# A change to a kernel

A Trainium2 kernel in Tile for eight cores. Each change is traced through the code before it is run; then its result is given, and at the end why.

## The inputs

From the reference program:

~~~python
D_MODEL = 1024
BATCH = 1
SEQ = 2048
DEPTH = 1
CHUNK = 64
N_MIXERS = 4
EXPAND = 2
D_INNER = EXPAND * D_MODEL
EPS = 1e-6
CONV_K = 31
FOX_HEAD_DIM = 128
FOX_HEADS = D_INNER // FOX_HEAD_DIM
QUERY_BLOCK = 128
GLA_HEADS = 4
GLA_KEY_DIM = D_INNER // 2
GLA_DK = GLA_KEY_DIM // GLA_HEADS
GLA_DV = D_INNER // GLA_HEADS
GLA_GATE_RANK = 16
GLA_GATE_NORM = 16.0
LRU_CONV_K = 4
LRU_BLOCKS = 16
LRU_BLOCK_W = D_INNER // LRU_BLOCKS
LRU_C = 8.0
kernel_name = "hybrid_interleaved_conv_fox_gla_rglru"
_drawn_inputs = setup_float32
def setup_float32(seed: int = 0) -> dict:
    key = jax.random.key(0)
    ks = iter(jax.random.split(key, 40))
    f32 = jnp.float32
    def nrm(shape, scale):
        return jax.random.normal(next(ks), shape, f32) * scale
    def gain(shape):
        return 1.0 + nrm(shape, 0.01)
    n0, n1, n2, n3 = _count(0), _count(1), _count(2), _count(3)
    E, D = D_INNER, D_MODEL
    a0 = jax.random.uniform(next(ks), (n3, E), f32, 0.9, 0.999)
    s = a0 ** (1.0 / LRU_C)
    lam = jnp.log(s) - jnp.log1p(-s)
    return {
        "x": nrm((BATCH, SEQ, D), 1.0),
        "norm_g": gain((DEPTH, D)),
        "final_g": gain((D,)),
        "conv_w_in": nrm((n0, D, 3 * E), D ** -0.5),
        "conv_w_dw": nrm((n0, CONV_K, E), CONV_K ** -0.5),
        "conv_b_dw": nrm((n0, E), 0.02),
        "conv_ln_g": gain((n0, E)),
        "conv_ln_b": nrm((n0, E), 0.02),
        "conv_w_out": nrm((n0, E, D), E ** -0.5),
        "fox_w_in": nrm((n1, D, 4 * E + FOX_HEADS), D ** -0.5),
        "fox_b_f": 2.0 + nrm((n1, FOX_HEADS), 0.5),
        "fox_w_out": nrm((n1, E, D), E ** -0.5),
        "gla_w_in": nrm((n2, D, 2 * GLA_KEY_DIM + 2 * E), D ** -0.5),
        "gla_w_g1": nrm((n2, D, GLA_GATE_RANK), D ** -0.5),
        "gla_w_g2": nrm((n2, GLA_GATE_RANK, GLA_KEY_DIM), GLA_GATE_RANK ** -0.5),
        "gla_b_g": nrm((n2, GLA_KEY_DIM), 0.02),
        "gla_gn_g": gain((n2, GLA_DV)),
        "gla_w_out": nrm((n2, E, D), E ** -0.5),
        "lru_w_in": nrm((n3, D, 2 * E), D ** -0.5),
        "lru_w_conv": nrm((n3, LRU_CONV_K, E), LRU_CONV_K ** -0.5),
        "lru_b_conv": nrm((n3, E), 0.02),
        "lru_w_a": nrm((n3, LRU_BLOCKS, LRU_BLOCK_W, LRU_BLOCK_W), LRU_BLOCK_W ** -0.5),
        "lru_b_a": nrm((n3, E), 0.02),
        "lru_w_x": nrm((n3, LRU_BLOCKS, LRU_BLOCK_W, LRU_BLOCK_W), LRU_BLOCK_W ** -0.5),
        "lru_b_x": nrm((n3, E), 0.02),
        "lru_lam": lam,
        "lru_w_out": nrm((n3, E, D), E ** -0.5),
    }
def setup_float32(seed=0):
    import zlib
    import numpy as np
    out = dict(_drawn_inputs(seed))
    spreads = {}
    factors = {'norm_g': 24.663,
     'final_g': 200.0,
     'conv_b_dw': 46.43,
     'conv_ln_g': 200.0,
     'conv_ln_b': 129.333}
    for name, (base, spread) in spreads.items():
        noise = np.random.default_rng([zlib.crc32(name.encode()), seed]).standard_normal(out[name].shape)
        drawn = base * np.exp(spread * noise) if base else spread * noise
        out[name] = __import__('jax').numpy.asarray(drawn.astype(out[name].dtype))
    for name, factor in factors.items():
        out[name] = (out[name] * factor).astype(out[name].dtype)
    return out
def setup_inputs():
    return {k: jnp.asarray(v).astype(jnp.bfloat16) for k, v in setup_float32(0).items()}
~~~

## The kernel

This version passes the check below.

~~~python
import concourse.bass as bass
import concourse.tile as tile
from concourse import mybir
from concourse.libnrt import ArmIdentity, CoreAddress, get_dma_mask_from_physical
from concourse.masks import make_identity
from concourse.replica_groups import logical_to_physical_core_id
F32 = mybir.dt.float32
BF16 = mybir.dt.bfloat16
ALU = mybir.AluOpType
ACT = mybir.ActivationFunctionType
GROUPS = [list(range(8))]
D = 1024
E = 2048
K = 31
EPS = 1e-6
def input_shard_spec():
    all8 = ("core_a", "core_b", "hbm")
    return {
        "conv_w_dw": (None, None, all8),
        "conv_b_dw": (None, all8),
    }
def kernel(tc: tile.TileContext, ins: dict, outs: list) -> None:
    nc = tc.nc
    x, w_in, w_out = ins["x"], ins["conv_w_in"], ins["conv_w_out"]
    w_dw, b_dw = ins["conv_w_dw"], ins["conv_b_dw"]
    out = outs[0]
    pid = nc.sync.partition_id()
    def after(dma, inst, why):
        tc.add_manual_dep(
            dma.ins, inst.ins.name,
            mybir.DependencyInfo(mybir.DependencyClass.Sync, mybir.DependencyReason.DATA), reason=why,
        )
    with (
        tc.tile_pool(name="const", bufs=1) as cp,
        tc.tile_pool(name="work", bufs=2) as wp,
        tc.tile_pool(name="ps_ab", bufs=3, space=bass.MemoryType.PSUM) as ps_ab,
        tc.tile_pool(name="ps_co", bufs=3, space=bass.MemoryType.PSUM) as ps_co,
        tc.tile_pool(name="ps_m", bufs=2, space=bass.MemoryType.PSUM) as ps_m,
    ):
        xo = cp.tile([128, 2, D], BF16, name="xo")
        for h in range(2):
            nc.sync.dma_start(out=xo[:, h, :], in_=x[0, bass.ds(pid * 128 + h * 1024, 128), :])
        gbr = cp.tile([32, 128], BF16, name="gbr")
        gnr = cp.tile([8, 128], BF16, name="gnr")
        nc.scalar.dma_start(out=gnr[:], in_=ins["norm_g"][0].rearrange("(a p) -> a p", p=128))
        w_in_k = w_in[0].rearrange("(k p) n -> p k n", p=128)
        w_out_k = w_out[0].rearrange("(k p) n -> p k n", p=128)
        wg = cp.tile([128, 8, E], BF16, name="wg")
        wab = cp.tile([128, 8, 2, 256], BF16, name="wab", tag="wab")
        wo = cp.tile([128, 16, D], BF16, name="wo")
        def load_wab(g):
            return nc.sync.dma_start(out=wab[:, :, g, :], in_=w_in_k[:, :, bass.ds(pid * 256 + g * E, 256)])
        def load_wg(lo, hi):
            return nc.sync.dma_start(out=wg[:, :, lo:hi], in_=w_in_k[:, :, 2 * E + lo : 2 * E + hi])
        load_wg(0, 256)
        load_wab(1)
        load_wg(256, 512)
        order = tc.manual_schedule(engines={mybir.EngineType.PE, mybir.EngineType.Pool})
        order.__enter__()
        head = tc.manual_schedule(engines={mybir.EngineType.DVE, mybir.EngineType.Activation})
        head.__enter__()
        mhalf = cp.tile([128, 1], F32, name="mhalf")
        nc.vector.memset(mhalf[:], -0.5)
        zw = wp.tile([128, 512], BF16, name="zw", tag="v")
        nc.vector.memset(zw[:], 0.0)
        ident = cp.tile([128, 128], BF16, name="ident")
        make_identity(nc, ident[:])
        tri = wp.tile([128, 128], BF16, name="tri", tag="t1", bufs=4)
        nc.gpsimd.memset(tri[:], 0.5)
        nc.gpsimd.affine_select(
            out=tri[:], in_=tri[:], compare_op=ALU.is_ge, fill=0.0, base=0, pattern=[[1, 128]], channel_multiplier=-1
        )
        onesb = cp.tile([128, 128], BF16, name="onesb")
        nc.vector.memset(onesb[:], 1.0)
        V = cp.tile([128, 64], BF16, name="V")
        nc.vector.memset(V[:], 0.0)
        warm = cp.tile([128, 1], F32, name="warm")
        nc.scalar.activation(warm[:], mhalf[:], ACT.Silu)
        wdw = cp.tile([32, 256], BF16, name="wdw")
        nc.scalar.dma_start(out=wdw[0:K, :], in_=w_dw[0])
        pw = ps_ab.tile([128, 512], F32, name="pw", tag="ab")
        def keep_warm(n):
            for i in range(n):
                nc.tensor.matmul(pw[:], lhsT=zw[:, 0:128], rhs=zw[:], start=True, stop=True)
        keep_warm(13)
        W = cp.tile([128, 2, 64, 128], BF16, name="W")
        def zero_w(eng, i):
            return eng.memset(W[:, i // 4, (i % 4) * 16 : (i % 4) * 16 + 16, :].bitcast(F32), 0.0)
        for i in range(4):
            zero_w(nc.gpsimd, i)
        big = cp.tile([128, 4, 64], BF16, name="bigp")
        idq = ident[:].rearrange("p (c j) -> p c j", c=4)
        nc.vector.tensor_copy(big[:, :, 2:34], idq)
        nc.vector.tensor_copy(big[:, :, 34:64], idq[:, :, 0:30])
        nc.vector.tensor_copy(big[:, :, 0:2], idq[:, :, 30:32])
        pm = cp.tile([128, 32, 4, 32], BF16, name="pm", tag="vT")
        ba = big[:]
        nc.vector.tensor_copy(pm[:], bass.AP(ba.tensor, ba.offset + 1, [ba.ap[0], (1, 32), (64, 4), (1, 32)]))
        for i in range(4, 5):
            zero_w(nc.vector, i)
        def rstd_of(ms, add, tag):
            r = wp.tile([128, 1], F32, name="rs_" + tag, tag="rs_" + tag)
            ms2 = wp.tile([128, 1], F32, name="ms_" + tag, tag="ms_" + tag)
            nc.vector.tensor_scalar(ms2[:], ms, add, None, ALU.add)
            nc.gpsimd.tensor_tensor(out=r[:], in0=ms2[:], in1=mhalf[:], op=ALU.pow)
            return r
        def w_taps(blk):
            pes = []
            for q16 in range(2):
                pe = ps_co.tile([128, 16, 32], F32, name="pe", tag="co")
                pes.append(pe)
                for qq in range(16):
                    q = q16 * 16 + qq
                    nc.tensor.matmul(
                        pe[:, qq, :], lhsT=pm[:, 31 - q].rearrange("p c j -> p (c j)"),
                        rhs=V[:, blk * 32 : blk * 32 + 32], start=True, stop=True,
                    )
            return pes
        def w_fill(blk, pes):
            Em = wp.tile([128, 2, 32, 32], BF16, name="Em", tag="Em", bufs=1)
            for q16 in range(2):
                qs = slice(q16 * 16, q16 * 16 + 16)
                for m in range(2):
                    nc.vector.tensor_tensor(
                        out=Em[:, m, :, qs],
                        in0=pes[q16][:].rearrange("p q j -> p j q"),
                        in1=mask[:, m, qs].unsqueeze(1).to_broadcast([128, 32, 16]),
                        op=ALU.mult,
                    )
            for cg in range(4):
                ps = slice(cg * 32, cg * 32 + 32)
                dst = W[ps, :, blk * 32 : blk * 32 + 32, cg * 32 : cg * 32 + 32]
                if cg < 3:
                    nc.vector.tensor_copy(dst, Em[ps])
                else:
                    nc.scalar.activation(dst, Em[ps], ACT.Copy)
        pgb = ps_m.tile([128, 8], BF16, name="pgb", tag="m")
        nc.tensor.transpose(pgb[:], gnr[:], ident[0:8, 0:8])
        gb = cp.tile([128, 40], F32, name="gb")
        hno = cp.tile([128, 2, 2, 8, 64], BF16, name="hno")
        hnb = [cp.tile([128, 2, 8, 512], BF16, name=f"hnb{h}", tag=f"hna{h}") for h in range(2)]
        hna = [[hnb[h][:, c] for c in range(2)] for h in range(2)]
        ya = [[cp.tile([128, 8, 128], BF16, name=f"ya{h}{b}") for b in range(2)] for h in range(2)]
        ys = [[cp.tile([128, 8, 128], BF16, name=f"ys{h}{b}", tag=f"ys{h}{b}") for b in range(2)] for h in range(2)]
        early = tc.collective(
            replica_groups=GROUPS,
            shared_outs=[t[:] for t in hnb] + [t[:] for p in ya for t in p],
            sems=8,
        )
        cc = early.__enter__()
        def send(i, dst, src, **pattern):
            inc = cc.remote_dma_broadcast_einops(dst, src, remote_sem=cc.sems[i], **pattern)
            cc.wait_inc(cc.sems[i], inc, acquire=[dst])
        rx = []
        def row_sums(h):
            sq = wp.tile([128, D], BF16, name="sq", tag="sq", bufs=1)
            ss = wp.tile([128, 2], F32, name="ss", tag="ss")
            nc.scalar.activation(
                sq[:, 0:512], xo[:, h, 0:512], ACT.Square, scale=1.0 / 32.0, accum_out=ss[:, 0:1]
            )
            nc.vector.scalar_tensor_tensor(
                sq[:, 512:1024], xo[:, h, 512:1024], 1.0 / D, xo[:, h, 512:1024], ALU.mult, ALU.mult,
                accum_out=ss[:, 1:2],
            )
            nc.vector.tensor_scalar(ss[:, 1:2], ss[:, 1:2], EPS, None, ALU.add)
            return ss
        ss0 = row_sums(0)
        rx.append(rstd_of(ss0[:, 0:1], ss0[:, 1:2], "x"))
        ss1 = row_sums(1)
        nc.vector.tensor_copy(gb[:, 32:40], pgb[:])
        nc.scalar.dma_start(out=gbr[0:16, :], in_=ins["conv_ln_g"][0].rearrange("(a p) -> a p", p=128))
        nc.scalar.dma_start(out=gbr[16:32, :], in_=ins["conv_ln_b"][0].rearrange("(a p) -> a p", p=128))
        bbc = cp.tile([128, 256], BF16, name="bbc")
        nc.scalar.dma_start(out=bbc[:], in_=b_dw[0:1, :].to_broadcast([128, 256]))
        pts = []
        sg = cp.tile([128, 2, 2, 8, 128], BF16, name="sg")
        def gate(cb, hs):
            pg = ps_m.tile([128, 2, 128], F32, name="pg", tag="m")
            n = len(hs)
            for k in range(8):
                nc.tensor.matmul(
                    pg[:, 0:n, :], lhsT=wg[:, k, cb * 128 : cb * 128 + 128],
                    rhs=hno[:, hs[0] : hs[0] + n, :, k, :], start=(k == 0), stop=(k == 7),
                )
            nc.scalar.activation(sg[:, hs[0] : hs[0] + n, cb % 2, cb // 2, :], pg[:, 0:n, :], ACT.Silu)
        def scale_rows(h):
            hn = wp.tile([128, D], BF16, name="hn", tag="hn")
            nc.vector.tensor_scalar(hn[:], xo[:, h, :], rx[h][:], None, ALU.mult)
            pt = ps_m.tile([128, 8, 128], BF16, name="pt", tag="m")
            pts.append(pt)
            for k in range(8):
                nc.tensor.transpose(pt[:, k, :], hn[:, k * 128 : (k + 1) * 128], ident[:])
        def share_rows(h):
            for c in range(2):
                cp_hn = nc.vector.tensor_tensor(
                    out=hno[:, h, c], in0=pts[h][:, :, c * 64 : c * 64 + 64],
                    in1=gb[:, 32:40].unsqueeze(2).to_broadcast([128, 8, 64]), op=ALU.mult,
                )
                send(h * 2 + c, hna[h][c], hno[:, h, c].rearrange("p k t -> p (k t)"), repeat="R p f -> S p R f")
                if h == 0 and c == 0:
                    after(load_wab(0), cp_hn, "first gather first")
        keep_warm(4)
        scale_rows(0)
        rx.append(rstd_of(ss1[:, 0:1], ss1[:, 1:2], "x"))
        keep_warm(5)
        share_rows(0)
        for cb in range(2):
            gate(cb, [0])
        scale_rows(1)
        mask = cp.tile([128, 2, 32], BF16, name="mask")
        for cg in range(4):
            ps = slice(cg * 32, cg * 32 + 32)
            nc.vector.tensor_copy(
                V[cg * 32 : cg * 32 + K, :].rearrange("k (b j) -> k b j", b=2),
                wdw[0:K, :].rearrange("k (b c j) -> k b c j", b=2, c=4)[:, :, cg, :],
            )
            nc.vector.tensor_copy(mask[ps, 0, :], tri[ps, cg * 32 : cg * 32 + 32])
        nc.vector.tensor_scalar(mask[:, 1, :], mask[:, 0, :], -1.0, 0.5, ALU.mult, ALU.add)
        pes0 = w_taps(0)
        share_rows(1)
        biasT = cp.tile([128, 2, 32], BF16, name="biasT")
        for cg in range(4):
            ps = slice(cg * 32, cg * 32 + 32)
            nc.vector.tensor_copy(biasT[ps], bbc[ps, :].rearrange("k (b c j) -> k b c j", b=2, c=4)[:, :, cg, :])
        identf = cp.tile([128, 128], F32, name="identf")
        nc.vector.tensor_copy(identf[:], ident[:])
        for cb in range(2, 4):
            gate(cb, [0])
        for cb in range(4):
            gate(cb, [1])
        pgb2 = ps_m.tile([128, 32], BF16, name="pgb2", tag="m")
        nc.tensor.transpose(pgb2[:], gbr[:], ident[0:32, 0:32])
        nc.vector.tensor_copy(gb[:, 0:32], pgb2[:])
        for i in range(5, 8):
            zero_w(nc.vector, i)
        w_fill(0, pes0)
        head.__exit__(None, None, None)
        vT = cp.tile([128, 2, 65, 32], BF16, name="vT", tag="vT")
        nc.vector.memset(vT[:, :, 0, :], 0.0)
        tanhs = []
        def ab(h, blk, c):
            hr = hna[h][c].rearrange("p r (k t) -> p k r t", k=8)
            pa = ps_ab.tile([128, 512], F32, name="pa", tag="ab")
            pb = ps_ab.tile([128, 512], F32, name="pb", tag="ab")
            for g, pp in ((1, pb), (0, pa)):
                for k in range(8):
                    nc.tensor.matmul(
                        pp[:], lhsT=wab[:, k, g, blk * 128 : blk * 128 + 128],
                        rhs=hr[:, k], start=(k == 0), stop=(k == 7),
                    )
            th = wp.tile([128, 512], F32, name="th", tag="th")
            tanhs.append(nc.scalar.activation(th[:], pb[:], ACT.Tanh, scale=0.5))
            v = wp.tile([128, 512], BF16, name="v", tag="v")
            nc.vector.scalar_tensor_tensor(v[:], th[:], 1.0, pa[:], ALU.add, ALU.mult)
            dst = vT[:, blk, 1 + h * 32 : 33 + h * 32, :].rearrange("p (r c i) j -> p r c (i j)", r=8, c=2)[:, :, c, :]
            nc.vector.transpose(dst, v[:].rearrange("p (r t) -> p r t", r=8))
        def conv(h, blk):
            yv = wp.tile([128, 32, 32], BF16, name="yv", tag="hn")
            for jh in range(2):
                pc = ps_co.tile([128, 16, 32], F32, name="pc", tag="co")
                for jj in range(16):
                    j = jh * 16 + jj
                    for m in range(2):
                        nc.tensor.matmul(
                            pc[:, jj, :], lhsT=W[:, m, blk * 32 + j, :],
                            rhs=vT[:, blk, h * 32 + 1 - m : h * 32 + 33 - m, j],
                            start=(m == 0), stop=(m == 1),
                        )
                nc.vector.tensor_tensor(
                    out=yv[:, :, jh * 16 : jh * 16 + 16].rearrange("p b j -> p j b"),
                    in0=pc[:],
                    in1=biasT[:, blk, jh * 16 : jh * 16 + 16].unsqueeze(2).to_broadcast([128, 16, 32]),
                    op=ALU.add,
                )
            nc.vector.transpose(ys[h][blk][:].rearrange("p s t -> p (s t)"), yv[:].rearrange("p b j -> p (b j)"))
            send(
                4 + h * 2 + blk, ya[h][blk][:].rearrange("p s t -> p (s t)"), ys[h][blk][:].rearrange("p s t -> p (s t)"),
                rearrange="R p (S f) -> S p (R f)", sizes={"f": 128},
            )
        z = [None, None]
        bc = [None, None]
        stat = [None, None]
        def sums(h):
            y = ya[h]
            pgm = ps_m.tile([128, 128], F32, name="pgm", tag="m")
            psm = ps_co.tile([128, 4], F32, name="psm", tag="co")
            for i in range(16):
                nc.tensor.matmul(
                    psm[:, 0:1], lhsT=y[i // 8][:, i % 8, :], rhs=onesb[:, 0:1], start=(i == 0), stop=(i == 15)
                )
            for i in range(16):
                yc = y[i // 8][:, i % 8, :]
                nc.tensor.matmul(pgm[:], lhsT=yc, rhs=yc, start=(i == 0), stop=(i == 15))
            dg = wp.tile([128, 128], F32, name="dg", tag="dg")
            st = wp.tile([128, 3], F32, name="st", tag="st")
            dm = wp.tile([128, 2, 128], BF16, name="dm", tag="dm")
            nc.vector.tensor_scalar(st[:, 0:1], psm[:, 0:1], 1.0 / E, None, ALU.mult)
            nc.vector.tensor_tensor(out=st[:, 1:2], in0=st[:, 0:1], in1=st[:, 0:1], op=ALU.mult)
            nc.vector.scalar_tensor_tensor(
                dg[:], pgm[:], 1.0 / E, identf[:], ALU.mult, ALU.mult, accum_out=st[:, 2:3]
            )
            ms = wp.tile([128, 1], F32, name="ms_y", tag="ms_y")
            nc.vector.tensor_scalar(ms[:], st[:, 2:3], st[:, 1:2], EPS, ALU.subtract, ALU.add)
            rs = wp.tile([128, 1], F32, name="rs_y", tag="rs_y")
            nc.gpsimd.tensor_tensor(out=rs[:], in0=ms[:], in1=mhalf[:], op=ALU.pow)
            nc.vector.tensor_scalar(dm[:, 0, :], identf[:], st[:, 0:1], None, ALU.mult)
            nc.vector.tensor_scalar(dm[:, 1, :], identf[:], rs[:], None, ALU.mult)
            stat[h] = dm
        def spread(h):
            dm = stat[h]
            pbc = ps_m.tile([128, 2, 128], F32, name="pbc", tag="m")
            b = wp.tile([128, 2, 128], BF16, name="bc", tag="bc")
            nc.tensor.matmul(pbc[:], lhsT=onesb[:], rhs=dm[:], start=True, stop=True)
            nc.vector.tensor_copy(b[:], pbc[:])
            bc[h] = b
        def normalise(h, qs):
            b = bc[h]
            if z[h] is None:
                z[h] = [cp.tile([128, 8, 128], BF16, name=f"z{h}{b}", tag=f"ys{h}{b}") for b in range(2)]
            for q in qs:
                rs = slice(q * 2, q * 2 + 2)
                for blk in range(2):
                    t1 = wp.tile([128, 2, 128], BF16, name="t1", tag="t1", bufs=4)
                    nc.vector.tensor_tensor(
                        out=t1[:], in0=ya[h][blk][:, rs, :], in1=b[:, 0:1, :].to_broadcast([128, 2, 128]),
                        op=ALU.subtract,
                    )
                    nc.vector.tensor_tensor(
                        out=t1[:], in0=t1[:], in1=b[:, 1:2, :].to_broadcast([128, 2, 128]), op=ALU.mult
                    )
                    t2 = wp.tile([128, 2, 128], BF16, name="t2", tag="t2", bufs=4)
                    for i in range(2):
                        cb = (q * 2 + i) * 2 + blk
                        nc.scalar.activation(
                            t2[:, i, :], t1[:, i, :], ACT.Silu, bias=gb[:, 16 + cb : 17 + cb], scale=gb[:, cb : cb + 1]
                        )
                    nc.vector.tensor_tensor(out=z[h][blk][:, rs, :], in0=t2[:], in1=sg[:, h, blk, rs, :], op=ALU.mult)
        po = [[None, None], [None, None]]
        def resid(h):
            for dh in range(2):
                pool, tag = (ps_ab, "ab") if h == 0 else (ps_co, "co")
                po[h][dh] = pool.tile([128, 512], F32, name="po", tag=tag)
                nc.tensor.matmul(
                    po[h][dh][:], lhsT=ident[:], rhs=xo[:, h, dh * 512 : dh * 512 + 512], start=True, stop=False
                )
        def proj(h, cbs, dhs):
            for cb in cbs:
                for dh in dhs:
                    nc.tensor.matmul(
                        po[h][dh][:], lhsT=z[h][cb % 2][:, cb // 2, :], rhs=wo[:, cb, dh * 512 : dh * 512 + 512],
                        start=False, stop=(cb == 15),
                    )
        fg = cp.tile([128, D], BF16, name="fg")
        def finish(h):
            of = [wp.tile([128, 512], F32, name=f"of{dh}", tag="th") for dh in range(2)]
            ss = wp.tile([128, 2], F32, name="ss2", tag="ss2")
            ob = wp.tile([128, D], BF16, name="ob", tag="hn")
            for dh in range(2):
                ds = slice(dh * 512, dh * 512 + 512)
                sq = wp.tile([128, 512], BF16, name="sq2", tag="sq", bufs=1)
                nc.scalar.activation(sq[:], po[h][dh][:], ACT.Square, scale=1.0 / 32.0, accum_out=ss[:, dh : dh + 1])
                nc.vector.tensor_tensor(out=of[dh][:], in0=po[h][dh][:], in1=fg[:, ds], op=ALU.mult)
                if dh == 0:
                    nc.vector.tensor_scalar(ss[:, 0:1], ss[:, 0:1], EPS, None, ALU.add)
            r = rstd_of(ss[:, 1:2], ss[:, 0:1], "o")
            nc.vector.tensor_scalar(ob[:, 0:512], of[0][:], r[:], None, ALU.mult)
            if h == 0:
                nc.vector.tensor_scalar(ob[:, 512:1024], of[1][:], r[:], None, ALU.mult)
            else:
                nc.scalar.activation(ob[:, 512:1024], of[1][:], ACT.Copy, scale=r[:])
            gather_to_root(h, ob)
        def gather_to_root(h, ob):
            dst = og[h]
            arriving = {}
            for k in range(8):
                me = ArmIdentity(k, n=128)
                root = logical_to_physical_core_id(me.logical - me.logical % 8, 0)
                if me.pa.phys != root:
                    arriving[me.logical % 8] = get_dma_mask_from_physical(me.pa.phys, root).bit_count()
            for arm in tc.SwitchCoreId([mybir.EngineType.Pool], n=128):
                rank = arm.logical % 8
                root = logical_to_physical_core_id(arm.logical - rank, arm.node_id_4)
                if rank:
                    to = CoreAddress.from_physical(root)
                    late.remote_dma(
                        dst[:, rank], ob[:], remote_sem=late.sems[rank if h else 0], pid=to.pnc, routing_id=to.rid,
                        dma_engine_mask=get_dma_mask_from_physical(arm.pa.phys, root),
                    )
                elif h == 0:
                    late.wait_entry_barrier(synchronizes=[dst[:]])
                    late.wait_inc(late.sems[0], sum(arriving.values()), acquire=[dst[:]])
                else:
                    for r in range(1, 8):
                        late.wait_inc(late.sems[r], arriving[r], acquire=[dst[:, r]])
            rows = out[0, h * 1024 : h * 1024 + 1024, :].rearrange("(r p) f -> p r f", p=128)
            with tc.If(pid == 0):
                nc.sync.dma_start(out=rows[:, 0, :], in_=ob[:])
                if h == 0:
                    nc.sync.dma_start(out=rows[:, 1:8, :], in_=dst[:, 1:8, :])
                else:
                    for r in (1, 2, 4, 5, 6, 7, 3):
                        nc.sync.dma_start(out=rows[:, r, :], in_=dst[:, r, :])
        ab(0, 0, 0)
        w_fill(1, w_taps(1))
        for lo, hi in ((512, 1024), (1024, 1536), (1536, 2048)):
            after(load_wg(lo, hi), tanhs[0], "gathers first")
        for c in range(4):
            after(
                nc.sync.dma_start(out=wo[:, c * 4 : (c + 1) * 4, :], in_=w_out_k[:, c * 4 : (c + 1) * 4, :]),
                tanhs[0], "gathers first",
            )
        after(
            nc.sync.dma_start(out=fg[:], in_=ins["final_g"][:].unsqueeze(0).to_broadcast([128, D])),
            tanhs[0], "gathers first",
        )
        ab(0, 1, 0)
        ab(0, 0, 1)
        ab(0, 1, 1)
        conv(0, 0)
        for cb in range(4, 8):
            gate(cb, [0])
        conv(0, 1)
        for cb in range(8, 16):
            gate(cb, [0])
        ab(1, 0, 0)
        sums(0)
        ab(1, 0, 1)
        spread(0)
        normalise(0, [0, 1])
        ab(1, 1, 0)
        conv(1, 0)
        normalise(0, [2, 3])
        ab(1, 1, 1)
        resid(0)
        proj(0, range(0, 4), [0, 1])
        conv(1, 1)
        proj(0, range(4, 16), [0, 1])
        sums(1)
        for cb in range(4, 11):
            gate(cb, [1])
        spread(1)
        for cb in range(11, 16):
            gate(cb, [1])
        normalise(1, [0, 1, 2, 3])
        early.__exit__(None, None, None)
        og = [cp.tile([128, 8, 1024], BF16, name=f"og{h}", tag=f"hna{h}") for h in range(2)]
        late_cm = tc.collective(replica_groups=GROUPS, shared_outs=[t[:] for t in og], sems=8)
        late = late_cm.__enter__()
        finish(0)
        resid(1)
        proj(1, range(0, 12), [0, 1])
        proj(1, range(12, 16), [0])
        proj(1, range(12, 16), [1])
        with tc.manual_schedule(engines={mybir.EngineType.DVE, mybir.EngineType.Activation}):
            finish(1)
        late_cm.__exit__(None, None, None)
        order.__exit__(None, None, None)
~~~

## The check

Each version is built for the chip and then run in the instruction-level simulator with its race detector on. The run must end, and the outputs must be finite and agree with the reference within bounds. A version can fail by a data race, a semaphore race, a deadlock, NaN or inf, wrong values, a read of memory that it has not written, or a refusal by the build. The simulator fills memory that was never written with NaN and refuses most reads of bytes that still belong to an earlier tile. Tile gives a tile its slot at its first write; tiles of one tag take their slots in the order in which the code first writes them, while other ready work may be reordered; a deadlock over slots is found when the kernel is built.

## Change 1, to the kernel above

~~~diff
--- before.py
+++ after.py
@@ -25,6 +25,7 @@
     w_dw, b_dw = ins["conv_w_dw"], ins["conv_b_dw"]
     out = outs[0]
     pid = nc.sync.partition_id()
+    pid_v = nc.vector.partition_id()
     def after(dma, inst, why):
         tc.add_manual_dep(
             dma.ins, inst.ins.name,
@@ -82,7 +83,11 @@
         def keep_warm(n):
             for i in range(n):
                 nc.tensor.matmul(pw[:], lhsT=zw[:, 0:128], rhs=zw[:], start=True, stop=True)
-        keep_warm(13)
+        keep_warm(9)
+        pgb = ps_m.tile([128, 8], BF16, name="pgb", tag="m")
+        nc.tensor.transpose(pgb[:], gnr[:], ident[0:8, 0:8])
+        gb = cp.tile([128, 40], F32, name="gb")
+        keep_warm(9)
         W = cp.tile([128, 2, 64, 128], BF16, name="W")
         def zero_w(eng, i):
             return eng.memset(W[:, i // 4, (i % 4) * 16 : (i % 4) * 16 + 16, :].bitcast(F32), 0.0)
@@ -134,9 +139,6 @@
                     nc.vector.tensor_copy(dst, Em[ps])
                 else:
                     nc.scalar.activation(dst, Em[ps], ACT.Copy)
-        pgb = ps_m.tile([128, 8], BF16, name="pgb", tag="m")
-        nc.tensor.transpose(pgb[:], gnr[:], ident[0:8, 0:8])
-        gb = cp.tile([128, 40], F32, name="gb")
         hno = cp.tile([128, 2, 2, 8, 64], BF16, name="hno")
         hnb = [cp.tile([128, 2, 8, 512], BF16, name=f"hnb{h}", tag=f"hna{h}") for h in range(2)]
         hna = [[hnb[h][:, c] for c in range(2)] for h in range(2)]
@@ -167,7 +169,6 @@
         ss0 = row_sums(0)
         rx.append(rstd_of(ss0[:, 0:1], ss0[:, 1:2], "x"))
         ss1 = row_sums(1)
-        nc.vector.tensor_copy(gb[:, 32:40], pgb[:])
         nc.scalar.dma_start(out=gbr[0:16, :], in_=ins["conv_ln_g"][0].rearrange("(a p) -> a p", p=128))
         nc.scalar.dma_start(out=gbr[16:32, :], in_=ins["conv_ln_b"][0].rearrange("(a p) -> a p", p=128))
         bbc = cp.tile([128, 256], BF16, name="bbc")
@@ -188,6 +189,8 @@
             nc.vector.tensor_scalar(hn[:], xo[:, h, :], rx[h][:], None, ALU.mult)
             pt = ps_m.tile([128, 8, 128], BF16, name="pt", tag="m")
             pts.append(pt)
+            if h == 0:
+                nc.vector.tensor_copy(gb[:, 32:40], pgb[:])
             for k in range(8):
                 nc.tensor.transpose(pt[:, k, :], hn[:, k * 128 : (k + 1) * 128], ident[:])
         def share_rows(h):
@@ -199,7 +202,6 @@
                 send(h * 2 + c, hna[h][c], hno[:, h, c].rearrange("p k t -> p (k t)"), repeat="R p f -> S p R f")
                 if h == 0 and c == 0:
                     after(load_wab(0), cp_hn, "first gather first")
-        keep_warm(4)
         scale_rows(0)
         rx.append(rstd_of(ss1[:, 0:1], ss1[:, 1:2], "x"))
         keep_warm(5)
@@ -230,10 +232,10 @@
             gate(cb, [1])
         pgb2 = ps_m.tile([128, 32], BF16, name="pgb2", tag="m")
         nc.tensor.transpose(pgb2[:], gbr[:], ident[0:32, 0:32])
-        nc.vector.tensor_copy(gb[:, 0:32], pgb2[:])
         for i in range(5, 8):
             zero_w(nc.vector, i)
         w_fill(0, pes0)
+        nc.vector.tensor_copy(gb[:, 0:32], pgb2[:])
         head.__exit__(None, None, None)
         vT = cp.tile([128, 2, 65, 32], BF16, name="vT", tag="vT")
         nc.vector.memset(vT[:, :, 0, :], 0.0)
@@ -351,55 +353,85 @@
                         start=False, stop=(cb == 15),
                     )
         fg = cp.tile([128, D], BF16, name="fg")
-        def finish(h):
+        arriving = {}
+        for k in range(8):
+            place = ArmIdentity(k, n=128)
+            home = logical_to_physical_core_id(place.logical - place.logical % 8, 0)
+            if place.pa.phys != home:
+                arriving[place.logical % 8] = get_dma_mask_from_physical(place.pa.phys, home).bit_count()
+        def to_root(dst, src, sem_of, waits, barrier=None):
+            for arm in tc.SwitchCoreId([mybir.EngineType.Pool], n=128):
+                rank = arm.logical % 8
+                home = logical_to_physical_core_id(arm.logical - rank, arm.node_id_4)
+                if rank:
+                    to = CoreAddress.from_physical(home)
+                    late.remote_dma(
+                        dst(rank), src, remote_sem=late.sems[sem_of(rank)], pid=to.pnc, routing_id=to.rid,
+                        dma_engine_mask=get_dma_mask_from_physical(arm.pa.phys, home),
+                    )
+                else:
+                    if barrier is not None:
+                        late.wait_entry_barrier(synchronizes=[barrier])
+                    for sem, count, ap in waits:
+                        late.wait_inc(late.sems[sem], count, acquire=[ap])
+        def square_sum(h, dh, ss):
+            sq = wp.tile([128, 512], BF16, name="sq2", tag="sq", bufs=1)
+            nc.scalar.activation(sq[:], po[h][dh][:], ACT.Square, scale=1.0 / 32.0, accum_out=ss[:, dh : dh + 1])
+        def rows_of(h):
+            return out[0, h * 1024 : h * 1024 + 1024, :].rearrange("(r p) f -> p r f", p=128)
+        def finish_first():
             of = [wp.tile([128, 512], F32, name=f"of{dh}", tag="th") for dh in range(2)]
             ss = wp.tile([128, 2], F32, name="ss2", tag="ss2")
             ob = wp.tile([128, D], BF16, name="ob", tag="hn")
             for dh in range(2):
                 ds = slice(dh * 512, dh * 512 + 512)
-                sq = wp.tile([128, 512], BF16, name="sq2", tag="sq", bufs=1)
-                nc.scalar.activation(sq[:], po[h][dh][:], ACT.Square, scale=1.0 / 32.0, accum_out=ss[:, dh : dh + 1])
-                nc.vector.tensor_tensor(out=of[dh][:], in0=po[h][dh][:], in1=fg[:, ds], op=ALU.mult)
+                square_sum(0, dh, ss)
+                nc.vector.tensor_tensor(out=of[dh][:], in0=po[0][dh][:], in1=fg[:, ds], op=ALU.mult)
                 if dh == 0:
                     nc.vector.tensor_scalar(ss[:, 0:1], ss[:, 0:1], EPS, None, ALU.add)
             r = rstd_of(ss[:, 1:2], ss[:, 0:1], "o")
-            nc.vector.tensor_scalar(ob[:, 0:512], of[0][:], r[:], None, ALU.mult)
-            if h == 0:
-                nc.vector.tensor_scalar(ob[:, 512:1024], of[1][:], r[:], None, ALU.mult)
-            else:
-                nc.scalar.activation(ob[:, 512:1024], of[1][:], ACT.Copy, scale=r[:])
-            gather_to_root(h, ob)
-        def gather_to_root(h, ob):
-            dst = og[h]
-            arriving = {}
-            for k in range(8):
-                me = ArmIdentity(k, n=128)
-                root = logical_to_physical_core_id(me.logical - me.logical % 8, 0)
-                if me.pa.phys != root:
-                    arriving[me.logical % 8] = get_dma_mask_from_physical(me.pa.phys, root).bit_count()
-            for arm in tc.SwitchCoreId([mybir.EngineType.Pool], n=128):
-                rank = arm.logical % 8
-                root = logical_to_physical_core_id(arm.logical - rank, arm.node_id_4)
-                if rank:
-                    to = CoreAddress.from_physical(root)
-                    late.remote_dma(
-                        dst[:, rank], ob[:], remote_sem=late.sems[rank if h else 0], pid=to.pnc, routing_id=to.rid,
-                        dma_engine_mask=get_dma_mask_from_physical(arm.pa.phys, root),
-                    )
-                elif h == 0:
-                    late.wait_entry_barrier(synchronizes=[dst[:]])
-                    late.wait_inc(late.sems[0], sum(arriving.values()), acquire=[dst[:]])
-                else:
-                    for r in range(1, 8):
-                        late.wait_inc(late.sems[r], arriving[r], acquire=[dst[:, r]])
-            rows = out[0, h * 1024 : h * 1024 + 1024, :].rearrange("(r p) f -> p r f", p=128)
+            for dh in range(2):
+                nc.vector.tensor_scalar(ob[:, dh * 512 : dh * 512 + 512], of[dh][:], r[:], None, ALU.mult)
+            dst = og[0]
+            to_root(
+                lambda rank: dst[:, rank], ob[:], lambda rank: 0,
+                [(0, sum(arriving.values()), dst[:])], barrier=dst[:],
+            )
             with tc.If(pid == 0):
-                nc.sync.dma_start(out=rows[:, 0, :], in_=ob[:])
-                if h == 0:
-                    nc.sync.dma_start(out=rows[:, 1:8, :], in_=dst[:, 1:8, :])
-                else:
-                    for r in (1, 2, 4, 5, 6, 7, 3):
-                        nc.sync.dma_start(out=rows[:, r, :], in_=dst[:, r, :])
+                nc.sync.dma_start(out=rows_of(0)[:, 0, :], in_=ob[:])
+                nc.sync.dma_start(out=rows_of(0)[:, 1:8, :], in_=dst[:, 1:8, :])
+        ob1f = cp.tile([128, D // 2 + 1], F32, name="ob1")
+        ob1 = ob1f[:].bitcast(BF16)
+        ss1o = cp.tile([128, 2], F32, name="ss1o")
+        def finish_left():
+            square_sum(1, 0, ss1o)
+            nc.vector.tensor_tensor(out=ob1[:, 0:512], in0=po[1][0][:], in1=fg[:, 0:512], op=ALU.mult)
+            nc.vector.tensor_scalar(ss1o[:, 0:1], ss1o[:, 0:1], EPS, None, ALU.add)
+            dst = og[1]
+            to_root(lambda rank: dst[:, rank, 0:256], ob1f[:, 0:256], lambda rank: rank, [])
+        def finish_right():
+            of = wp.tile([128, 512], F32, name="of", tag="th")
+            ms = wp.tile([128, 1], F32, name="ms_o", tag="ms_o")
+            rcol = ob1f[:, 512:513]
+            square_sum(1, 1, ss1o)
+            nc.vector.tensor_tensor(out=of[:], in0=po[1][1][:], in1=fg[:, 512:1024], op=ALU.mult)
+            nc.vector.tensor_scalar(ms[:], ss1o[:, 1:2], ss1o[:, 0:1], None, ALU.add)
+            nc.gpsimd.tensor_tensor(out=rcol, in0=ms[:], in1=mhalf[:], op=ALU.pow)
+            nc.vector.tensor_scalar(ob1[:, 512:768], of[:, 0:256], rcol, None, ALU.mult)
+            nc.scalar.activation(ob1[:, 768:1024], of[:, 256:512], ACT.Copy, scale=rcol)
+            dst = og[1]
+            to_root(
+                lambda rank: dst[:, rank, 256:513], ob1f[:, 256:513], lambda rank: rank,
+                [(rank, 2 * arriving[rank], dst[:, rank]) for rank in range(1, 8)],
+            )
+            rows = rows_of(1)
+            for arm in tc.Switch({mybir.EngineType.SP: pid, mybir.EngineType.DVE: pid_v}, 8):
+                if arm == 0:
+                    for rank in (0, 1, 2, 4, 5, 6, 7, 3):
+                        full = ob1f[:] if rank == 0 else dst[:, rank]
+                        half = full.bitcast(BF16)
+                        nc.vector.tensor_scalar(half[:, 0:512], half[:, 0:512], full[:, 512:513], None, ALU.mult)
+                        nc.sync.dma_start(out=rows[:, rank, :], in_=half[:, 0:D])
         ab(0, 0, 0)
         w_fill(1, w_taps(1))
         for lo, hi in ((512, 1024), (1024, 1536), (1536, 2048)):
@@ -434,24 +466,30 @@
         resid(0)
         proj(0, range(0, 4), [0, 1])
         conv(1, 1)
-        proj(0, range(4, 16), [0, 1])
+        proj(0, range(4, 12), [0, 1])
+        for cb in range(4, 8):
+            gate(cb, [1])
         sums(1)
-        for cb in range(4, 11):
+        for cb in range(8, 12):
             gate(cb, [1])
         spread(1)
-        for cb in range(11, 16):
+        for cb in range(12, 16):
             gate(cb, [1])
+        proj(0, range(12, 16), [0, 1])
         normalise(1, [0, 1, 2, 3])
         early.__exit__(None, None, None)
-        og = [cp.tile([128, 8, 1024], BF16, name=f"og{h}", tag=f"hna{h}") for h in range(2)]
+        og = [
+            cp.tile([128, 8, D], BF16, name="og0", tag="hna0"),
+            cp.tile([128, 8, D // 2 + 1], F32, name="og1", tag="hna1"),
+        ]
         late_cm = tc.collective(replica_groups=GROUPS, shared_outs=[t[:] for t in og], sems=8)
         late = late_cm.__enter__()
-        finish(0)
+        finish_first()
         resid(1)
-        proj(1, range(0, 12), [0, 1])
-        proj(1, range(12, 16), [0])
-        proj(1, range(12, 16), [1])
+        proj(1, range(0, 16), [0])
+        proj(1, range(0, 16), [1])
+        finish_left()
         with tc.manual_schedule(engines={mybir.EngineType.DVE, mybir.EngineType.Activation}):
-            finish(1)
+            finish_right()
         late_cm.__exit__(None, None, None)
         order.__exit__(None, None, None)
~~~

### Trace

1. Hunks in order.
 - `pid_v = nc.vector.partition_id()`: a second register, on DVE.
 - `keep_warm(13)` becomes 9, then the `pgb` transpose and `gb`, then 9. Touches `pw` (tag "ab"), `pgb` (tag "m").
 - The old `pgb` lines go; the `gb[:, 32:40]` copy moves into `scale_rows(0)`; `keep_warm(4)` goes.
 - The `gb[:, 0:32]` copy moves behind `w_fill(0, pes0)`.
 - `finish`/`gather_to_root` become `to_root`, `square_sum`, `finish_first`, `finish_left`, `finish_right`, with new `ob1f`, `ss1o`, and a two-engine `tc.Switch`.
 - `proj(0)` is split 4..11 and 12..15; gates for h=1 are regrouped.
 - `og1` becomes F32 `[128, 8, 513]`, tag "hna1"; `proj(1)` runs dh 0 then dh 1.

2. `pgb` moved early. The transpose reads `gnr`, whose DMA was issued near the top, and `ident`, made on Pool before. Tag "m" has 2 slots: `pgb` takes the first, `pt` of h=0 the second, `pg` of `gate(0,[0])` needs the first back. Could PE wait for a DVE copy that itself waits for PE? The copy stands after the `hn` multiply and before the `pt` transposes, and needs only the earlier `pgb` transpose. `share_rows(0)` reads `gb[:, 32:40]` later on the same DVE list. No cycle.

3. `pgb2`. Its copy now follows three memsets and `w_fill(0)`. `w_fill` waits for `pes0`, produced earlier on PE. The next tag "m" users are `gate(4..7,[0])`, after `conv(0,0)`; DVE reaches the copy without them. `gb[:, 0:32]` is first read in `normalise(0, ...)`, later in the code.

4. Regrouped PE work. pg9 needs `pgm` or pg8 released; `pgm` is released by the DVE `dg` instruction, which waits on earlier matmuls only. `po[0]` keeps two of three "ab" banks with an open group from cb 11 to cb 12; no other matmul writes those banks, since gates use "m" and sums "m"/"co". The Trainium skill's PSUM page says `first_mm` clears bits only in its own bank and quadrants, so the partial sums survive. cb 15 still comes last, with `stop`. For h=1 each dh walks cb 0..15, in a bank seeded by `resid(1)`.

5. Space. `og1` takes 8·513·4 = 16416 bytes against 16384; `ob1` 2052, padded 2080; `ss1o` 32. Is there room? Const, in bytes: xo 4096, gbr and gnr 512, wg 32768, wab 8192, wo 32768, mhalf and warm 64, ident and onesb 512, V 128, wdw 512, W 32768, bigp 512, vT 8320, gb 160, hno 4096, hna0 16384, hna1 16416, ya 8192, ys 8192, bbc 512, sg 8192, mask and biasT 256, identf 512, fg 2048, ob1 and ss1o 2112: 188224. Work: v 2048, t1 2048, t2 2048, nine small tags 576, Em 4096, sq 2048, hn 4096, th 4096, dg, dm, bc 3072: 24128. Total 212352. The skill's SBUF page gives 224 KiB less 16 KiB, 212992. It fits with a few hundred bytes left.

6. Layout of `ob1f`. Float columns 0..255 hold bf16 0..511, 256..511 hold 512..1023, and 512 holds `rcol`. The left send takes `0:256`, written by the `po[1][0]` times `fg` product. The right send takes `256:513`: bf16 512..767 by DVE, 768..1023 by ACT, `rcol` by Pool `pow`. Every byte sent is written first. `ss1o[:, 0:1]` gets the Square sum then EPS, `[:, 1:2]` the second sum; `ms` adds them. The `pow` has SBUF operands only, so Pool is legal.

7. Semaphores in `late`. h=0: sem 0 gets all seven arrivals and the root waits for `sum(arriving.values())`. h=1: rank r increments sem r by `arriving[r]` twice, and the root waits once for `2 * arriving[r]`. Can the left send alone meet that? It supplies at most half, so only both complete sends reach the value. For r=1, 4 and 7 the index is r, within `sems=8`. The order of the two sends does not matter. The root's arm in `finish_left` has `barrier=None` and an empty list, so it does nothing.

8. Reuse of the hna slots. `early.__exit__` precedes the `og` tiles, `late` names both in `shared_outs`, and the root waits on the entry barrier in `finish_first`. `og1` starts in the larger shared slot on every core alike.

9. The final `Switch`. Only arm 0 works. For rank 0: `full` is `ob1f`, DVE scales bf16 0..511 in place by `full[:, 512:513]`, SP stores `half[:, 0:D]`. For rank 4: `dst[:, 4]`, 513 floats, cast to 1026 bf16, same action. Rank 3 last. Does DVE read before arrival? The Pool `wait_inc` acquires `dst[:, rank]`, and Tile orders a later access of the same tile after it. Is the in-place write a race with the send from `ob1f`? Rank 0 sends nothing; other ranks do not enter arm 0. DVE to SP inside the arm is an ordinary tile dependency, store after write. The scalar column is bf16 1024..1025, outside both the write and the stored range. The scalar is fp32, legal as a pointer scalar with bf16 data.

10. Values. The left half is `po * fg`, rounded to bf16, then times r, rounded again; the right half is scaled from the F32 `of` tile. r multiplies each element exactly once in both halves, on rank 0 and on the others. A second bf16 rounding adds about 0.4 percent at most per element.

11. Pool order: pow h=0, `to_root` h=0, left send, pow h=1, right send and waits. A non-root core never waits for root data there; the root's waits are met by sends of the other ranks. "th" and "sq" slots go round by earlier accesses only. No loop.

12. Weighed: the riskiest new access is DVE's in-place scaling of `dst[:, rank]`, closed by `(rank, 2 * arriving[rank], dst[:, rank])`. The remaining doubt is the few hundred bytes of room and how the two-engine `Switch` with seven empty arms is built; no printed line shows either failing. The forecast is that the version passes.

Verdict before the run: it passes the check (chance of passing: 75 in 100).

### Result

The version passed the check.

## Why change 1 passed

A near version produced NaN or inf:

~~~text
concourse.bass_interp.WorkerFailure: Worker process crashed during simulation: 2 (exit code 1), 4 (exit code 1)
Worker 2 raised bass_rust.NonfiniteError: ob1_411 has 1 nan elements, 0.0015199416342412452%
(The other workers' errors are in this exception's `raised`, and on stderr.)
~~~

From that version to this one (the hunks that bear on the fault; one other is left out):

~~~diff
--- before.py
+++ after.py
@@ -401,5 +401,6 @@
                 nc.sync.dma_start(out=rows_of(0)[:, 0, :], in_=ob[:])
                 nc.sync.dma_start(out=rows_of(0)[:, 1:8, :], in_=dst[:, 1:8, :])
-        ob1 = cp.tile([128, D + 2], BF16, name="ob1")
+        ob1f = cp.tile([128, D // 2 + 1], F32, name="ob1")
+        ob1 = ob1f[:].bitcast(BF16)
         ss1o = cp.tile([128, 2], F32, name="ss1o")
         def finish_left():
@@ -408,9 +409,9 @@
             nc.vector.tensor_scalar(ss1o[:, 0:1], ss1o[:, 0:1], EPS, None, ALU.add)
             dst = og[1]
-            to_root(lambda rank: dst[:, rank, 0:512], ob1[:, 0:512], lambda rank: rank, [])
+            to_root(lambda rank: dst[:, rank, 0:256], ob1f[:, 0:256], lambda rank: rank, [])
         def finish_right():
             of = wp.tile([128, 512], F32, name="of", tag="th")
             ms = wp.tile([128, 1], F32, name="ms_o", tag="ms_o")
-            rcol = ob1[:, D : D + 2].bitcast(F32)
+            rcol = ob1f[:, 512:513]
             square_sum(1, 1, ss1o)
             nc.vector.tensor_tensor(out=of[:], in0=po[1][1][:], in1=fg[:, 512:1024], op=ALU.mult)
@@ -421,5 +422,5 @@
             dst = og[1]
             to_root(
-                lambda rank: dst[:, rank, 512 : D + 2], ob1[:, 512 : D + 2], lambda rank: rank,
+                lambda rank: dst[:, rank, 256:513], ob1f[:, 256:513], lambda rank: rank,
                 [(rank, 2 * arriving[rank], dst[:, rank]) for rank in range(1, 8)],
             )
@@ -479,5 +479,8 @@
         normalise(1, [0, 1, 2, 3])
         early.__exit__(None, None, None)
-        og = [cp.tile([128, 8, 1024 + 2 * h], BF16, name=f"og{h}", tag=f"hna{h}") for h in range(2)]
+        og = [
+            cp.tile([128, 8, D], BF16, name="og0", tag="hna0"),
+            cp.tile([128, 8, D // 2 + 1], F32, name="og1", tag="hna1"),
+        ]
         late_cm = tc.collective(replica_groups=GROUPS, shared_outs=[t[:] for t in og], sems=8)
         late = late_cm.__enter__()
~~~

The riskiest place is the float factor that travels beside bf16 rows. Pool's `pow` writes it to `rcol = ob1f[:, 512:513]`, and the right send carries it as `ob1f[:, 256:513]`, an F32 access. Later bf16 views, `half[:, 0:512]` and `half[:, 0:D]`, stop before its two halves, columns 1024 and 1025.

The near version kept `ob1` in BF16 and sent `ob1[:, 512 : D + 2]`: 514 columns on 128 partitions, 65792 elements. One of 65792 is 0.00151994 percent, the message's figure. The whole tile would hold 131328. The message names no instruction, but the count points to this send, likely its source check. A finite fp32 factor's low 16 bits can spell a bf16 NaN; only workers 2 and 4 are listed, which fits a value-dependent pattern.

The message's count and the pass together imply the rule: elements are tested for NaN in the access's dtype. Two finite bf16 values viewed as one F32 stay finite, because the upper value supplies the exponent. `ob1f = cp.tile([128, D // 2 + 1], F32, name="ob1")` and the F32 `og1` therefore keep the copy clean. The bits moved were the same, so chip harm is unlikely; not run.

The trace in hindsight. The forecast was right. Step 6 came nearest, laying out the F32 columns and `rcol`, but no step asked whether an fp32 factor read as bf16 could count as NaN, the risk the near run shows. Step 11 is false in "right send and waits" as Pool order: `wait_inc` there has no `block_collective=True`, so it executes nothing on Pool; later accesses of `dst[:, rank]` wait. Step 9's "The Pool `wait_inc`" errs in the same way: no Pool wait stands there, and the root's own DVE and SP accesses of `dst[:, rank]` are what wait for the count, so its conclusion holds. The sums in step 5 recount to 188224, 24128 and 212352, with a few hundred bytes spare. The run settles step 12's doubts: the space and the `Switch` with seven empty arms both build. Step 7's `2 * arriving[rank]` holds, since each rank sends twice.

To carry over. When a change packs an fp32 value into a bf16 buffer that is sent whole, check the dtype of every access covering it: under this simulator's NaN check, its low half can read as NaN.
